# A change to a kernel

A Trainium2 kernel in raw Bass. Each change is traced through the code before it is run; then its result is given, and at the end why.

## The inputs

From the reference program:

~~~python
D_MODEL = 1024
BATCH = 1
SEQ = 256
DEPTH = 1
PLE_DIM = 256
SGU_CHUNK = 128
SGU_GROUPS = 8
SGU_WIDTH = D_MODEL
SGU_GROUP_DIM = SGU_WIDTH // SGU_GROUPS
ATT_HEADS = 16
HEAD_DIM = 64
ATT_WIDTH = ATT_HEADS * HEAD_DIM
MOBA_BLOCK = 256
MOBA_TOPK = 3
Q_CHUNK = 64
REL_BUCKETS = 32
REL_MAX_DIST = 1024
D_FF = 4 * D_MODEL
EPS = 1e-6
SPLITS = (SGU_WIDTH, SGU_WIDTH, ATT_WIDTH, ATT_WIDTH, ATT_WIDTH, D_MODEL, D_MODEL)
IN_COLS = sum(SPLITS)
_gather_blocks = jax.vmap(jax.vmap(lambda blocks, idx: blocks[idx]))
SSD_HEAD_DIM = 64
D_SSD = D_MODEL
SSD_HEADS = D_SSD // SSD_HEAD_DIM
SSD_GROUPS = 2
SSD_STATE = 128
CONV_K = 4
SSD_CHUNK = 128
CONV_CH = D_SSD + 2 * SSD_GROUPS * SSD_STATE
ATTN_HEAD_DIM = 64
D_ATTN = D_MODEL
ATTN_Q_HEADS = D_ATTN // ATTN_HEAD_DIM
ATTN_KV_HEADS = 2
Q_PER_KV = ATTN_Q_HEADS // ATTN_KV_HEADS
D_KV = ATTN_KV_HEADS * ATTN_HEAD_DIM
WINDOW = 128
ATTN_SCALE = ATTN_HEAD_DIM ** -0.5
D_MIX = D_SSD + D_ATTN
MOE_GROUPS = 8
TOP_K = 2
def setup_inputs(seed=0):
    out = dict(first_inputs(seed))
    for name, value in second_inputs(seed + 1).items():
        if name != "x":
            out[name + "_2"] = value
    return out
def setup_inputs(seed=0):
    import zlib
    import numpy as np
    out = dict(_drawn_inputs(seed))
    spreads = {}
    factors = {'ln_v_g': 3.988,
     'ln_v_b': 6.666,
     'norm_ple_g': 5.083,
     'conv_b_2': 2.727,
     'd_skip_2': 6.491,
     'ssd_norm_2': 3.778,
     'attn_sinks_2': 5.111,
     'attn_norm_2': 2.793,
     'norm_ffn_2': 4.178,
     'norm_final_2': 2.818}
    for name, (base, spread) in spreads.items():
        noise = np.random.default_rng([zlib.crc32(name.encode()), seed]).standard_normal(out[name].shape)
        drawn = base * np.exp(spread * noise) if base else spread * noise
        out[name] = __import__('jax').numpy.asarray(drawn.astype(out[name].dtype))
    for name, factor in factors.items():
        out[name] = (out[name] * factor).astype(out[name].dtype)
    return out
~~~

## The kernel

This version passes the check below. Parts that the changes do not touch are left out, as marked.

~~~python
from contextlib import ExitStack
import math
import numpy as np
import concourse.bass as bass
from concourse import mybir
F32 = mybir.dt.float32
F32R = mybir.dt.float32r
I32 = mybir.dt.int32
ALU = mybir.AluOpType
ACT = mybir.ActivationFunctionType
AX_X = mybir.AxisListType.X
P = 128
D = 1024
S = 256
MT = S // P
KT = D // P
# ... lines 17 to 25 left out
NE, EG = 64, 8
# ... lines 27 to 34 left out
Q_SCALE = DH ** -0.5
# ... lines 36 to 59 left out
def program(nc, x_in, p_in, norm_mix_g, w_in, w_sgu, b_sgu, ln_v_g, ln_v_b, rel_bias, w_out, norm_ffn_g,
# ... lines 61 to 81 left out
    with ExitStack() as ctx:
        def sb(name, shape, dt=F32):
            return ctx.enter_context(nc.sbuf_tensor(name, shape, dt))
        def sem(name):
            return ctx.enter_context(nc.semaphore(name))
# ... lines 87 to 96 left out
        h_hi, heT, pick_r, pick_g, put, gates_seen, hT = in_turn(
            [("h_hi", [P, KT, S], F32R)],
            [("heT", [P, 4, P], F32), ("pick", [P, MT, 4, SLOTS], F32R), ("pick_g", [P, MT, 4, SLOTS], F32),
             ("put", [P, MT, P], F32R), ("gates_seen", [P, S], F32)],
            [("hT", [P, KT, S], F32)])
        hid_hi, hid_lo, t_hi, t_lo, xeT, _, h_e, y_lo, y_hi, areas = in_turn(
            [("hid_hi", [P, FT, S], F32R), ("hid_lo", [P, FT, S], F32R)],
            [("t_hi", [P, MT, D], F32R), ("t_lo", [P, MT, D], F32R), ("xeT", [P, KT, 2, P], F32),
             ("routing", [P, 2048 + 512], F32), ("h_e", [P, FE], F32), ("y_lo", [P, D], F32R), ("y_hi", [P, D], F32R)],
            [("areas", [P, 10, 2048], F32)])
        x = sb("x", [P, MT, D])
        soft = sb("soft", [P, 2, 384])
        softT = sb("softT", [P, 2, 384])
        cols = sb("cols", [P, NROWS + KT])
        ident = sb("ident", [P, P])
        upper = sb("upper", [P, P])
        above = sb("above", [P, P])
        ones = sb("ones", [P, P])
        one = sb("one", [P, 2])
        ffn_scale, mix_scale = sb("ffn_scale", [P, MT]), sb("mix_scale", [P, MT])
        window = sb("window", [P, S])
        table = sb("table", [BUCKETS + 1, HEADS])
        stats = sb("stats", [P, 16])
        peak = sb("peak", [P, 4, 2])
        head_sum = sb("head_sum", [P, 4, 4])
# ... lines 122 to 127 stand in the diff
        iota = sb("iota", [P, SLOTS])
        count_i = sb("count_i", [P, NE + 1], I32)
        iota_i = count_i[:, 0:SLOTS]
        def area(n, k=1):
            return areas[:, n:n + k, :].rearrange("p a n -> p (a n)")
        def rows_area(n):
            return area(n).rearrange("p (m c) -> p m c", m=MT)
        def cols_area(n, tiles=KT):
            return area(n, tiles * S // 2048).rearrange("p (k t) -> p k t", k=tiles)
        xn = rows_area(9)
        v_rows, u_rows, qT, kT, va, sga, sgb, yb = (rows_area(0), rows_area(1), cols_area(2), cols_area(3),
                                                   rows_area(4), rows_area(5), rows_area(6), rows_area(9))
        bias = area(7, 2).rearrange("p (h j) -> p h j", h=HEADS)
        w_s = area(7)[:, 0:1024].rearrange("p (g s) -> p g s", g=GROUPS)
        w_sT = area(7)[:, 1024:2048].rearrange("p (g s) -> p g s", g=GROUPS)
        small_rows, final_rows = area(5)[0:NROWS, 0:P], area(5)[0:KT, P:2 * P]
        ln_vecs = rows_area(4)
        hid = area(9)
        final_g = area(8)[:, 0:D]
        xg = rows_area(7)
        p_rows = area(8)[:, 1024:1536].rearrange("p (m c) -> p m c", m=MT)
        pT_hi, pT_lo = hid_hi[:, 0:2, :], hid_lo[:, 0:2, :]
        p_proj = rows_area(9)
        gate_rows = rows_area(5)
        q2T, xraw, xc, sz = (cols_area(0), area(1, 2)[:, 0:CT * (S + TAPS - 1)].rearrange("p (c t) -> p c t", c=CT),
                             area(3, 2)[:, 0:CT * S].rearrange("p (c t) -> p c t", c=CT), rows_area(5))
        scale_row = area(6)[:, 0:S]
        xtok, xdt, y, att = rows_area(6), rows_area(7), rows_area(8), rows_area(9)
        k2T = area(4)[:, 1024:1536].rearrange("p (g t) -> p g t", g=2)
        v2 = area(4)[:, 1536:1792].rearrange("p (m c) -> p m c", m=MT)
        b_tok = area(4)[:, 1792:2048].rearrange("p (g n) -> p g n", g=2)
        dt_cols = area(3)[0:HEADS, 0:S]
        decay = area(1).rearrange("p (h l) -> p h l", h=HEADS)
        state = area(2)[:, 0:1024]
# ... lines 162 to 170 stand in the diff
        logits = area(3)[:, 0:144].rearrange("p (m e) -> p m e", m=MT)
        one_hot = area(3)[:, 1100:1100 + 768].rearrange("p (n m e) -> p n m e", n=6, m=MT)
        marks, above_b, ones_b = (area(3)[:, 1100 + 128 * n:1100 + 128 * n + 64].bitcast(mybir.dt.bfloat16) for n in range(3))
        marks = marks.rearrange("p (m e) -> p m e", m=MT)
        def routing(at, *dims):
# ... lines 176 to 178 left out
            return area(3)[:, at:at + n].rearrange(spec, m=MT, **dict(zip(letters, dims)))
        tops, below, firsts, chosen = routing(144, 9), routing(162, 9, EG), routing(306, 9), routing(324, 9, EG)
        rest, tops2, below2, firsts2, chosen2 = (routing(468, 9, EG), routing(612, 9), routing(630, 9, EG), routing(774, 9),
# ... lines 182 to 187 stand in the diff
                                                                sem("bucket_loaded"), sem("heads_loaded"))
        dtw_loaded, router_loaded, line_stored, bias_loaded = (sem("dtw_loaded"), sem("router_loaded"),
                                                               sem("line_stored"), sem("bias_loaded"))
        gains_loaded, out_stored = sem("gains_loaded"), sem("out_stored")
# ... lines 192 to 208 left out
        merged, x_ready, hid_squared, hid_rounded, hid_ready = (sem("merged"), sem("x_ready"), sem("hid_squared"),
# ... lines 210 to 216 left out
        sums_made, sums_ready, cb_made, cb_ready = sem("sums_made"), sem("sums_ready"), sem("cb_made"), sem("cb_ready")
        end_exp, seg_made, seg_ready, decay_exp, decay_ready = sem("end_exp"), sem("seg_made"), sem("seg_ready"), sem("decay_exp"), sem("decay_ready")
# ... lines 219 to 226 stand in the diff
        gated, upped, silu_ready, he_ready = sem("gated"), sem("upped"), sem("silu_ready"), sem("he_ready")
        he_turned, heT_ready, put_turned, put_ready = sem("he_turned"), sem("heT_ready"), sem("put_turned"), sem("put_ready")
# ... lines 229 to 232 left out
        out_ready = sem("out_ready")
# ... lines 234 to 237 left out
            def link(ins):
                count[0] += 1
                ins.then_inc(step, 1)
                eng.wait_ge(step, count[0])
# ... lines 242 to 263 left out
        TURNS = [(xn, "norm_mix_g"), (yb, None), (x, "norm_ffn_g"), (x, "norm_ple_g"),
                 (x, "norm_mix_2"), (att, "attn_norm"), (y, "ssd_norm"), (x, "norm_ffn_2")]
        T_MIX, T_MERGED, T_FFN, T_PLE, T_MIX2, T_ATT, T_SSD, T_FFN2 = range(8)
        X_MLP, X_PLE, X_OUT1, X_MIX2, X_MOE = 4, 8, 10, 14, 18
# ... lines 268 to 276 left out
        def _(sp):
            sp.dma_start(x[:, :, :], x_in[0].rearrange("(m p) c -> p m c", p=P)).then_inc(x_loaded, 16)
            def load_rows():
# ... lines 280 to 283 left out
                for name, (first, n) in ROWS.items():
# ... lines 285 to 293 left out
                    sp.dma_start(small_rows[first:first + n], src).then_inc(rows_loaded, 16)
            for q in range(2 * NP):
# ... lines 296 to 303 left out
                if q == 1:
                    sp.dma_start(table[0:BUCKETS, :], rel_bias).then_inc(table_loaded, 16)
                    sp.dma_start(area(6)[0:BUCKETS + 1, 0:LINE], bucket_of_line).then_inc(bucket_loaded, 16)
                    sp.dma_start(w_s, w_sgu[0].rearrange("g t s -> t g s")).then_inc(ws_loaded, 16)
                if q == 3:
                    sp.dma_start(ln_vecs[:, 0, :], ln_v_g.to_broadcast([P, D])).then_inc(ln_loaded, 16)
                    sp.dma_start(ln_vecs[:, 1, :], ln_v_b.to_broadcast([P, D])).then_inc(ln_loaded, 16)
                if q == 11:
                    for n, v in enumerate((dt_bias, a_log, d_skip, attn_sinks)):
                        sp.dma_start(heads4[:, n, :], v.to_broadcast([P, HEADS])).then_inc(heads_loaded, 16)
# ... lines 314 to 343 left out
            sp.wait_ge(marks_done, 1)
# ... lines 345 to 352 left out
            for m in range(MT):
                sp.wait_ge(out_ready, m + 1)
                sp.dma_start(out[0, P * m:P * m + P, :], xn[:, m, :]).then_inc(out_stored, 16)
            sp.wait_ge(out_stored, 16 * MT)
        @block.gpsimd
        def _(pool):
# ... lines 359 to 384 left out
            pool.dma_start(final_g, norm_final_g.rearrange("(a n) -> a n", a=1).to_broadcast([P, D])).then_inc(final_loaded, 16)
            pool.dma_start(p_rows, p_in[0, 0].rearrange("(m p) c -> p m c", p=P)).then_inc(p_loaded, 16)
            for half in range(2):
                at = slice(512 * half, 512 * half + 512)
                pool.wait_ge(x_ready, X_MLP + 2 * half + 2)
                if half == 0:
                    pool.wait_ge(final_loaded, 16)
                nc.gpsimd.tensor_tensor(xg[:, :, at], x[:, :, at], final_g[:, at].unsqueeze(1).to_broadcast([P, MT, 512]),
# ... lines 393 to 395 left out
            for m in range(MT):
                nc.gpsimd.tensor_scalar(x[:, m, :], xg[:, m, :], stats[:, 8 + m:9 + m], 1.0, ALU.mult, ALU.mult).then_inc(x_ready, 1)
            nc.gpsimd.memset(xraw[:, :, 0:TAPS - 1], 0.0).then_inc(pads_zero, 1)
            pool.wait_ge(row_ready, 1)
            for j in range(3):
                pool.wait_ge(emptied_a, emptied("a", AT["xbc", j]))
# ... lines 402 to 425 stand in the diff
            act_ = nc.scalar.activation
            def sum_squares(src, n, squared, first=0):
                for i in range(D // n):
                    part = slice(n * i, n * i + n)
                    last = act_(squared[:, 0, part], src[:, 0, part], ACT.Square,
                                accum_out=stats[:, first + i:first + i + 1])
# ... lines 432 to 435 left out
            def norm(t, n_stats):
                norms[0] += 1
                act.wait_ge(mean_ready, norms[0])
                act_(stats[:, 4:4 + n_stats], stats[:, 4:4 + n_stats], ACT.Sqrt).then_inc(root_ready, 1)
# ... lines 440 to 445 left out
            def turn(t, places=range(4)):
                _, gain = TURNS[t]
# ... lines 448 to 463 left out
            def empty(kind, j):
                p = AT[kind, j]
                act.wait_ge(panel_done, p + 1)
                for b, engine in enumerate(EMPTIED_BY[kind]):
                    if engine != "a":
                        continue
                    bank = banks[pair_of(p) + b]
# ... lines 471 to 479 left out
                    elif kind in ("q", "k", "q2"):
                        dst = {"q": qT, "k": kT, "q2": q2T}[kind][:, 4 * j + 2 * b:4 * j + 2 * b + 2, :]
                        ins = act_(dst.rearrange("p k t -> p (k t)"), bank[:, :], ACT.Copy,
                                   scale=1.0 if kind == "k" else Q_SCALE)
# ... lines 484 to 497 left out
            def hidden(j):
                for b in range(2):
                    act.wait_ge(hid_squared, 2 * j + b + 1)
                    at = 1024 * (j % 2) + 512 * b
                    act_(hid_hi[:, 4 * j + 2 * b:4 * j + 2 * b + 2, :].rearrange("p k t -> p (k t)"), hid[:, at:at + 512],
                         ACT.Copy).then_inc(hid_rounded, 1)
# ... lines 504 to 511 left out
            def head_turned(n):
# ... lines 513 to 515 left out
                act_(softT[:, n % 2, :], banks[6 + n % 2][:, 0:384], ACT.Copy).then_inc(softT_ready, 1)
            act.wait_ge(consts_made, 1)
            norm_x(x_loaded, 16, xn)
            act_(xn[:, 1, :], x[:, 1, :], ACT.Copy, scale=stats[:, 9:10]).then_inc(xn_a, 1)
# ... lines 520 to 528 left out
            act_(stats[:, 14:16], stats[:, 14:16], ACT.Sqrt).then_inc(v_root, 1)
# ... lines 530 to 558 left out
            act_(pT_hi.rearrange("p k t -> p (k t)"), banks[0][:, :], ACT.Copy).then_inc(pT_rounded, 1)
# ... lines 560 to 562 left out
            for half in range(2):
                for m in range(MT):
                    act_(p_proj[:, m, 512 * half:512 * half + 512], banks[2 * half + m][:, :], ACT.Copy).then_inc(p_kept, 1)
# ... lines 566 to 574 left out
            act_(dtw_hi[:, :, :], dtw[:, :, :], ACT.Copy).then_inc(dtw_rounded, 1)
# ... lines 576 to 584 left out
            act.wait_ge(x_ready, X_PLE)
# ... lines 586 to 590 left out
            act_(stats[:, 4:8], stats[:, 4:8], ACT.Sqrt).then_inc(root_ready, 2)
# ... lines 592 to 598 left out
            act_(dts[:, 2], dts[:, 1], ACT.Exp, scale=-1.0).then_inc(dt_exp, 1)
# ... lines 600 to 622 left out
            for b in (1, 3):
                act.wait_ge(x_turned, b + 1)
                act_(xtok[:, b // 2, 512:1024], banks[b][:, :], ACT.Copy).then_inc(xtok_a, 1)
# ... lines 626 to 635 left out
            act_(state[:, 0:512], banks[0][:, :], ACT.Copy)
            act_(state[:, 512:1024], banks[1][:, :], ACT.Copy).then_inc(state_ready, 1)
# ... lines 638 to 645 left out
            for half in range(2):
                turn(T_FFN2, (2 * half + 1,))
                for m in range(MT):
                    part = slice(512 * half, 512 * half + 512)
                    last = act_(rows_area(2)[:, m, part], x[:, m, part], ACT.Square,
                                accum_out=stats[:, 2 * half + m:2 * half + m + 1])
            last.then_inc(squares, 1)
# ... lines 653 to 667 stand in the diff
                act_(h_e[:, :], banks[2][:, :], ACT.Silu).then_inc(silu_ready, 1)
                if odd and not last:
                    gather(couple + 1, 0)
                act.wait_ge(he_turned, i + 1)
                act_(heT[:, :, :].rearrange("p c s -> p (c s)"), banks[2][:, :], ACT.Copy).then_inc(heT_ready, 1)
                act.wait_ge(put_turned, i + 1)
                if not first:
                    act.wait_ge(ye_d, i)
                act_(gates_seen[:, :], banks[3][:, 0:S], ACT.Copy, accum_out=gate_of_slot).then_inc(gate_kept, 1)
                if odd and not last:
                    gather(couple + 1, 1)
                act.wait_ge(gate_kept, i + 1)
                act.wait_ge(downed, i + 1)
                for half in range(2):
                    act_(y_hi[:, 512 * half:512 * half + 512], banks[half][:, :], ACT.Copy, scale=gate_of_slot).then_inc(ye_a, 1)
            gather(0, 0)
            gather(0, 1, 2)
            experts(0, 0, first=True)
            experts(0, 1)
            act.wait_ge(marks_done, 1)
# ... lines 688 to 703 left out
            act.wait_ge(x_ready, X_MOE)
# ... lines 705 to 707 left out
        def _(pe):
# ... lines 709 to 723 left out
            def product(psum, a, a_at, b, b_at, start, stop, shared=False):
                for n, (i, j) in enumerate(((0, 0), (0, 1), (1, 0))):
                    last = mm(psum, a[i][a_at], b[j][b_at], start=(start and n == 0), stop=(stop and n == 2),
                              skip_group_check=shared)
# ... lines 728 to 769 left out
            def scores(n, q, k, k_tile):
# ... lines 771 to 774 left out
                bank = banks[4 + n % 2]
                mm(bank[:, 0:S], q[r, head // 2, P:S], k[r, k_tile, :], start=True, stop=True)
                mm(bank[:, S:S + P], q[r, head // 2, 0:P], k[r, k_tile, 0:P], start=True, stop=True).then_inc(scored, 1)
# ... lines 778 to 784 left out
            def values(n, v, c0):
                pe.wait_ge(softT_ready, n + 1)
                bank, b = banks[6 + n % 2], n % 2
                mm(bank[:, 384:448], softT[:, b, 256:384], v[:, 0, c0:c0 + DH], start=True, stop=True)
                mm(bank[:, 448:512], softT[:, b, 0:128], v[:, 0, c0:c0 + DH], start=True, stop=False)
                mm(bank[:, 448:512], softT[:, b, 128:256], v[:, 1, c0:c0 + DH], start=False, stop=True).then_inc(heads_out, 1)
# ... lines 791 to 793 left out
            turn_tile(banks[4][:, NROWS:NROWS + KT], final_rows, ident[0:KT, 0:KT]).then_inc(rows_turned, 1)
# ... lines 795 to 851 left out
            for j in range(8):
# ... lines 853 to 870 left out
                for k in range(KT):
                    if k % 4 == 0:
                        pe.wait_ge(w_ready, 2 * p + k // 4 + 1)
                    if j == 7 and k == 4:
                        pe.wait_ge(p_kept, 4)
                        pe.wait_ge(x_ready, 2)
# ... lines 877 to 884 left out
            pe.wait_ge(x_ready, X_MLP)
# ... lines 886 to 892 left out
            pe.wait_ge(x_ready, X_MLP + 2)
# ... lines 894 to 898 left out
            pe.wait_ge(x_ready, X_PLE)
# ... lines 900 to 1023 left out
            pe.wait_ge(x_ready, X_OUT1 + 2)
# ... lines 1025 to 1027 left out
            def route(half):
                pe.wait_ge(hT_d, 4 * T_FFN2 + half + 1)
                pe.wait_ge(hT_a, 4 * T_FFN2 + half + 1)
                for m in range(MT):
                    for k in range(4 * half, 4 * half + 4):
                        last = mm(banks[m][:, 0:72], hT[:, k, P * m:P * m + P], routerw[:, k, :], start=(k == 0), stop=(k == KT - 1))
                return last
            route(0)
            pe.wait_ge(x_ready, X_MIX2)
            turn(T_FFN2, (2, 3))
            route(1).then_inc(routed, 1)
# ... lines 1039 to 1041 left out
            pe.wait_ge(marks_ready, 1)
            pe.wait_ge(flags_made, 2)
            ranks = banks[3]
            mm(ranks[:, 0:NE], above_b, marks[:, 0, :], start=True, stop=True)
            mm(ranks[:, NE:2 * NE], ones_b, marks[:, 0, :], start=True, stop=False)
# ... lines 1047 to 1061 stand in the diff
                        for y in (y_hi, y_lo):
                            last = mm(banks[4 + 2 * m + half][:, :], put[:, m, :], y[:, 512 * half:512 * half + 512],
                                      start=False, stop=False)
                last.then_inc(scattered, 1)
            def experts(couple, odd, first_one=False, last_one=False):
                i = 2 * couple + odd
                pe.wait_ge(xe_a, 2 * couple + 2)
                pe.wait_ge(xe_d, 2 * couple + 2)
                for w, bank, done in (("gate", banks[2], gated), ("up", banks[3], upped)):
                    if w == "up" and not first_one:
                        pe.wait_ge(put_ready, i)
                    for e in range(2):
                        if w == "gate":
                            pe.wait_ge(pair_landed["odd_gate" if odd else w, e], 16 * (couple + 1))
                        else:
                            pe.wait_ge(pair_landed[w, e], 16 * (i + 1))
                    for k in range(KT):
                        for e in range(2):
                            last = mm(bank[SLOTS * e:SLOTS * e + SLOTS, :], xeT[:, k, odd, SLOTS * e:SLOTS * e + SLOTS],
                                      expert_panel(w, e, odd)[:, k, :], start=(k == 0), stop=(k == KT - 1))
# ... lines 1082 to 1085 left out
                if odd and not last_one:
                    pe.wait_ge(picked, couple + 2)
# ... lines 1088 to 1094 left out
                pe.wait_ge(picked_g, couple + 1)
# ... lines 1096 to 1099 left out
                if odd and not last_one:
                    pe.wait_ge(xe_a, 2 * couple + 3)
                    pe.wait_ge(xe_d, 2 * couple + 3)
                    gather(couple + 1, 1)
# ... lines 1104 to 1106 left out
                if odd and not last_one:
                    pe.wait_ge(xe_a, 2 * couple + 4)
                    pe.wait_ge(xe_d, 2 * couple + 4)
# ... lines 1110 to 1114 left out
                            last = mm(banks[half][SLOTS * e:SLOTS * e + SLOTS, :], heT[:, c, SLOTS * e:SLOTS * e + SLOTS],
                                      expert_panel("down", e, odd)[:, c, 512 * half:512 * half + 512],
                                      start=(c == 0), stop=(c == 3))
# ... lines 1118 to 1126 stand in the diff
                with pe.Fori(1, PAIRS // 2 - 1) as j:
                    experts(first + j, 0)
                    experts(first + j, 1)
                final = first + (PAIRS // 2 - 1)
                experts(final, 0)
                experts(final, 1, last_one=True)
                pe.wait_ge(put_ready, 2 * final + 2)
# ... lines 1134 to 1141 stand in the diff
            rest_of_pass(0)
            with pe.If(fullest > SLOTS):
                with pe.Fori(1, PASSES) as r:
# ... lines 1145 to 1150 left out
        def _(dve):
            link = linker(dve, dve_step)
            tt, ts, stt = nc.vector.tensor_tensor, nc.vector.tensor_scalar, nc.vector.scalar_tensor_tensor
            copy, recip = nc.vector.tensor_copy, nc.vector.reciprocal
            norms = [0]
            def sum_squares(src, n, squared, first=1):
                for i in range(D // n):
                    part = slice(n * i, n * i + n)
                    last = nc.vector.tensor_tensor_reduce(squared[:, 1, part], src[:, 1, part], src[:, 1, part], 1.0, 0.0,
                                                          ALU.mult, ALU.add, stats[:, first + i:first + i + 1])
                link(last)
            def rstd(n_stats, width, in_halves=False):
                norms[0] += 1
                dve.wait_ge(squares, norms[0])
                if in_halves:
                    link(tt(stats[:, 0:n_stats], stats[:, 0:n_stats], stats[:, n_stats:2 * n_stats], ALU.add))
                ts(stats[:, 4:4 + n_stats], stats[:, 0:n_stats], 1.0 / width, EPS, ALU.mult, ALU.add).then_inc(mean_ready, 1)
                dve.wait_ge(root_ready, norms[0])
                recip(stats[:, 8:8 + n_stats], stats[:, 4:4 + n_stats]).then_inc(rstd_ready, 1)
                dve.wait_ge(rstd_ready, norms[0])
            def turn(t, places=range(4)):
                _, gain = TURNS[t]
# ... lines 1173 to 1194 left out
            def hidden(j, next_split):
# ... lines 1196 to 1200 left out
                for b in range(2):
# ... lines 1202 to 1205 left out
                    tt(rest, part, rounded, ALU.subtract).then_inc(hid_ready, 1)
            def empty(kind, j):
                p = AT[kind, j]
                dve.wait_ge(panel_done, p + 1)
                for b, engine in enumerate(EMPTIED_BY[kind]):
                    if engine != "d":
                        continue
                    bank = banks[pair_of(p) + b]
# ... lines 1214 to 1229 left out
            def head_scores(n):
                b, h, bank = n % 2, n % HEADS, banks[4 + n % 2]
# ... lines 1232 to 1236 left out
                if n < HEADS:
                    tt(soft[:, b, 0:S], bank[:, 0:S], mask, ALU.add)
                    tt(soft[:, b, S:384], bank[:, S:384], own, ALU.add).then_inc(scores_taken, 1)
                else:
                    stt(soft[:, b, 0:S], bank[:, 0:S], mix_scale[:, 1:2], mask, ALU.mult, ALU.add)
                    stt(soft[:, b, S:384], bank[:, S:384], mix_scale[:, 0:1], own, ALU.mult, ALU.add).then_inc(scores_taken, 1)
# ... lines 1243 to 1249 left out
            def head_output(n, dst):
# ... lines 1251 to 1256 left out
                bank = banks[6 + b]
                ts(dst[:, 0, DH * h:DH * h + DH], bank[:, 384:448], head_sum[:, n % 4, 3:4], None, ALU.mult)
                ts(dst[:, 1, DH * h:DH * h + DH], bank[:, 448:512], head_sum[:, n % 4, 2:3], None, ALU.mult).then_inc(heads_kept, 1)
# ... lines 1260 to 1263 left out
            ts(xn[:, 0, :], x[:, 0, :], stats[:, 8:9], None, ALU.mult).then_inc(xn_d, 1)
            dve.wait_ge(rows_turned, 1)
            copy(cols[:, :], banks[4][:, 0:NROWS + KT]).then_inc(cols_ready, 1)
            dve.wait_ge(cols_ready, 1)
            both_gains = cols[:, ROWS["norm_mix_2"][0]:ROWS["norm_mix_2"][0] + KT]
            tt(both_gains, both_gains, cols[:, NROWS:NROWS + KT], ALU.mult).then_inc(mix_gain, 1)
# ... lines 1270 to 1274 left out
            copy(soft[0:HEADS, :, :].rearrange("p a b -> p (a b)")[:, 0:LINE], banks[5][0:HEADS, :]).then_inc(line_copied, 1)
            dve.wait_ge(ws_turned, 1)
            copy(w_sT[:, 0:4, :].rearrange("p g t -> p (g t)"), banks[6][:, :])
            copy(w_sT[:, 4:8, :].rearrange("p g t -> p (g t)"), banks[7][:, :]).then_inc(wsT_ready, 1)
# ... lines 1279 to 1287 left out
            ts(stats[:, 14:16], stats[:, 14:16], 1.0 / D, EPS, ALU.mult, ALU.add).then_inc(v_mean, 1)
# ... lines 1289 to 1357 left out
            def add_mlp(half):
                dve.wait_ge(panel_done, AT["ff2", 6 + half] + 1)
                for m in range(MT):
                    part = x[:, m, 512 * half:512 * half + 512]
                    stt(part, banks[4 + 2 * m + half][:, :], ffn_scale[:, m:m + 1], part, ALU.mult, ALU.add).then_inc(x_ready, 1)
# ... lines 1363 to 1369 left out
            dve.wait_ge(x_ready, X_MLP)
# ... lines 1371 to 1374 left out
            tt(dtw_lo[:, :, :], dtw[:, :, :], dtw_hi[:, :, :], ALU.subtract).then_inc(dtw_ready, 1)
            def add_ple(half):
# ... lines 1377 to 1379 left out
                for m in range(MT):
                    dve.wait_ge(emptied_a, emptied("a", AT["pg", half]) - 1 + m)
                    link(tt(gate_rows[:, m, at], gate_rows[:, m, at], p_proj[:, m, at], ALU.mult))
                    tt(x[:, m, at], x[:, m, at], gate_rows[:, m, at], ALU.add).then_inc(x_ready, 1)
# ... lines 1384 to 1390 left out
            dve.wait_ge(x_ready, X_PLE)
# ... lines 1392 to 1400 left out
            ts(stats[:, 6:8], stats[:, 6:8], 1.0 / D, EPS, ALU.mult, ALU.add).then_inc(mean_ready, 2)
# ... lines 1402 to 1407 left out
            copy(scale_row, banks[5][:, 0:S]).then_inc(row_ready, 1)
# ... lines 1409 to 1419 left out
            stt(dts[:, 1], dts[:, 0], -1.0, dts[:, 0], ALU.mult, ALU.max).then_inc(dt_in, 1)
            ts(neg_sink[:, :], heads4[:, 3, :], -1.0, None, ALU.mult).then_inc(sink_ready, 1)
            dve.wait_ge(sink_ready, 1)
            dve.wait_ge(dt_exp, 1)
            ts(dts[:, 3], dts[:, 2], 1.0, None, ALU.add).then_inc(dt_in, 1)
# ... lines 1425 to 1468 left out
            for b in (0, 2):
                dve.wait_ge(x_turned, b + 1)
                copy(xtok[:, b // 2, 0:512], banks[b][:, :]).then_inc(xtok_d, 1)
# ... lines 1472 to 1484 left out
            tt(dts[:, 7, 0], dts[:, 14, 0], dts[:, 6, 0], ALU.subtract).then_inc(sums_ready, 1)
            dve.wait_ge(cb_made, 1)
            tt(cbm.rearrange("p m g l -> p (m g) l"), banks[1][:, :].rearrange("p (n l) -> p n l", n=4),
               upper[:, :].unsqueeze(1).to_broadcast([P, 4, P]), ALU.mult).then_inc(cb_ready, 1)
# ... lines 1489 to 1502 left out
            def decays(n):
# ... lines 1504 to 1506 left out
                tt(part, part, cbm[:, m, q // 2:q // 2 + 1, :].to_broadcast([P, 4, P]), ALU.mult).then_inc(decay_ready, 1)
# ... lines 1508 to 1543 left out
            dve.wait_ge(x_ready, X_OUT1)
            for half in range(2):
                dve.wait_ge(panel_done, NP - 1 + half)
                for m in range(MT):
                    part = x[:, m, 512 * half:512 * half + 512]
                    tt(part, banks[4 + 2 * m + half][:, :], part, ALU.add).then_inc(x_ready, 1)
# ... lines 1550 to 1552 left out
            dve.wait_ge(routed, 1)
            for m in range(MT):
                last = ts(logits[:, m, :], banks[m][:, 0:72], stats[:, 8 + m:9 + m], None, ALU.mult)
# ... lines 1556 to 1559 left out
            row = lambda v: v.rearrange("p m g -> p (m g)")
            every = [P, MT * 9, EG]
            order = iota[:, 0:EG].unsqueeze(1).to_broadcast(every)
            def first_of(values, top, under, first, one):
                link(nc.vector.tensor_reduce(row(top), rows(values), AX_X, ALU.max))
                link(tt(rows(under), rows(values), row(top).unsqueeze(2).to_broadcast(every), ALU.is_lt))
                link(stt(rows(under), rows(under), 1000.0, order, ALU.mult, ALU.add))
                link(nc.vector.tensor_reduce(row(first), rows(under), AX_X, ALU.min))
                link(tt(rows(one), order, row(first).unsqueeze(2).to_broadcast(every), ALU.is_equal))
            first_of(scores, tops, below, firsts, chosen)
            group_one, best, second = chosen[:, :, 0, :], chosen[:, :, experts_only, :], chosen2[:, :, experts_only, :]
            link(stt(rows(rest), rows(chosen), -3e38, rows(scores), ALU.mult, ALU.add))
            first_of(rest, tops2, below2, firsts2, chosen2)
            in_group = group_one.unsqueeze(3).to_broadcast([P, MT, EG, EG])
            both = rest[:, :, experts_only, :]
            link(tt(rows(rest), rows(chosen), rows(chosen2), ALU.add))
            tt(marks.rearrange("p m (g e) -> p m g e", g=EG), both, in_group, ALU.mult).then_inc(marks_ready, 1)
            tt(steps, tops2[:, :, experts_only], tops[:, :, experts_only], ALU.subtract)
            tt(from_top, scores[:, :, 0, :], tops[:, :, 0:1].to_broadcast([P, MT, EG]), ALU.subtract).then_inc(route_max, 1)
            place = one_hot[:, 4]
            dve.wait_ge(marks_ready, 1)
# ... lines 1581 to 1590 stand in the diff
                link(recip(gate_one, gate_sum))
                link(ts(gate_two, step_exp, 1.0, None, ALU.add))
                link(recip(gate_two, gate_two))
                link(tt(gate_two, gate_two, gate_one.to_broadcast([P, MT, EG]), ALU.mult))
                link(tt(step_exp, step_exp, gate_two, ALU.mult))
                by = lambda v: v.unsqueeze(3).to_broadcast([P, MT, EG, EG])
                of_best, of_second = below[:, :, experts_only, :], below2[:, :, experts_only, :]
                link(tt(of_best, best, by(gate_two), ALU.mult))
                link(tt(of_second, second, by(step_exp), ALU.mult))
                link(tt(rows(below), rows(below), rows(below2), ALU.add))
                link(tt(one_hot[:, 3].rearrange("p m (g e) -> p m g e", g=EG), of_best, in_group, ALU.mult))
            slots4 = iota[:, :].unsqueeze(1).unsqueeze(1).to_broadcast([P, MT, 4, SLOTS])
            def choose(couple, at_pair, first=False):
                if not first:
                    dve.wait_ge(gathered, 4 * couple)
                    dve.wait_ge(picked_g, couple)
                at = bass.ds(at_pair * 4, 4)
                tt(pick_r[:, :, :, :], slots4, place[:, :, at].unsqueeze(3).to_broadcast([P, MT, 4, SLOTS]), ALU.is_equal).then_inc(picked, 1)
            def choose_gates(couple, at_pair):
                at = bass.ds(at_pair * 4, 4)
                dve.wait_ge(picked, couple + 1)
# ... lines 1612 to 1618 stand in the diff
                    choose(couple + 1, at_pair + 1)
                dve.wait_ge(silu_ready, i + 1)
                dve.wait_ge(upped, i + 1)
                tt(h_e[:, :], banks[3][:, :], h_e[:, :], ALU.mult).then_inc(he_ready, 1)
                if odd and not last:
                    gather(couple + 1, 0)
                    gather(couple + 1, 1)
                    dve.wait_ge(put_turned, i + 1)
                    choose_gates(couple + 1, at_pair + 1)
                dve.wait_ge(gate_kept, i + 1)
                if not first:
                    dve.wait_ge(scattered, i)
                ts(put[:, :, :].rearrange("p m t -> p (m t)"), banks[3][:, 0:S], 0.0, None, ALU.is_gt).then_inc(put_ready, 1)
                dve.wait_ge(downed, i + 1)
                for half in range(2):
                    dve.wait_ge(ye_a, 2 * i + half + 1)
                    last_part = stt(y_lo[:, 512 * half:512 * half + 512], banks[half][:, :], gate_of_slot,
# ... lines 1636 to 1644 stand in the diff
            fullest = dve.value_load(count_i[0:1, NE:NE + 1], min_val=0, max_val=S)
            with dve.Fori(1, PAIRS // 2 - 1) as j:
                experts(j, j, 0)
# ... lines 1648 to 1650 left out
            with dve.If(fullest > SLOTS):
                for r in range(1, PASSES):
                    couples = PAIRS // 2
                    ts(place, place, -float(SLOTS), None, ALU.add).then_inc(moved, 1)
                    dve.wait_ge(moved, r)
                    choose(r * couples, 0)
                    gather(r * couples, 0)
                    gather(r * couples, 1, 3)
# ... lines 1659 to 1665 left out
            for b in range(4):
                part = x[:, b // 2, 512 * (b % 2):512 * (b % 2) + 512]
                tt(part, banks[4 + b][:, :], part, ALU.add).then_inc(x_ready, 1)
            dve.wait_ge(x_ready, X_MOE)
# ... lines 1670 to 1676 stand in the diff
        'attn_norm_2', 'w_out_2', 'norm_ffn_2', 'w_router_group_2', 'w_router_expert_2', 'w_gate_2', 'w_up_2',
        'w_down_2', 'norm_final_2']
# ... lines 1679 to 1701 left out
~~~

## The check

Each version is built for the chip and then run in the instruction-level simulator with its race detector on. The run must end, and the outputs must be finite and agree with the reference within bounds. A version can fail by a data race, a semaphore race, a deadlock, NaN or inf, wrong values, a read of memory that it has not written, or a refusal by the build. The simulator fills memory that was never written with NaN and refuses most reads of bytes that still belong to an earlier tile.

## Change 1, to the kernel above

~~~diff
--- before.py
+++ after.py
@@ -122,6 +122,7 @@
         sink_e = sb("sink_e", [P, 4, 2])
         heads4 = sb("heads4", [P, 4, HEADS])
         neg_sink = sb("neg_sink", [P, HEADS])
+        moe_gain = sb("moe_gain", [P, KT])
         dtw_hi, dtw_lo = sb("dtw_hi", [P, KT, HEADS], F32R), sb("dtw_lo", [P, KT, HEADS], F32R)
         dts_all = sb("dts_all", [P, 16 * MT * HEADS])
         dtw = dts_all[:, 0:KT * HEADS].rearrange("p (k h) -> p k h", k=KT)
@@ -162,9 +163,8 @@
         xde = area(2)[:, 1024:2048]
         cbm = sb("cbm_all", [P, 512])[:, :].rearrange("p (m g l) -> p m g l", m=MT, g=2)
         dts = dts_all[:, :].rearrange("p (n m h) -> p n m h", n=16, m=MT)
-        t_all = rows_area(1)
         zeros = area(4)[:, 0:256].bitcast(mybir.dt.bfloat16)
-        gains = rows_area(5)
+        final_gain = area(5)[:, D:2 * D]
         routerw = area(4)[:, 512:512 + KT * (EG + NE)].rearrange("p (k n) -> p k n", k=KT)
         pick = pick_r[:, :, :, :].bitcast(F32)
         gate_of_slot = stats[:, 0:1]
@@ -182,6 +182,10 @@
                                                  routing(792, 9, EG))
         steps, from_top, step_exp, group_exp = routing(936, EG), routing(952, EG), routing(968, EG), routing(984, EG)
         gate_sum, gate_one, gate_two = routing(1000, 1), routing(1002, 1), routing(1004, EG)
+        def by_row(t):
+            return t.rearrange("t (k p) -> t k p", k=KT)
+        def by_column(row):
+            return row.rearrange("t (p k) -> t k p", k=KT)
         banks = [ctx.enter_context(nc.psum_tensor(f"bank{b}", [P, 512], F32)) for b in range(8)]
         x_loaded, p_loaded, rows_loaded, ws_loaded = sem("x_loaded"), sem("p_loaded"), sem("rows_loaded"), sem("ws_loaded")
         ln_loaded, table_loaded, bucket_loaded, heads_loaded = (sem("ln_loaded"), sem("table_loaded"),
@@ -219,8 +223,8 @@
         diag_made, diag_taken, xde_ready, state_made, state_ready, off_made = (sem("diag_made"), sem("diag_taken"), sem("xde_ready"),
                                                                                sem("state_made"), sem("state_ready"), sem("off_made"))
         y_gated, att_ready, wo2_done = sem("y_gated"), sem("att_ready"), sem("wo2_done")
-        t_made, t_rounded, t_ready, routed, route_max, route_exp, marks_ready, ranks_made, marks_done = (
-            sem("t_made"), sem("t_rounded"), sem("t_ready"), sem("routed"), sem("route_max"), sem("route_exp"), sem("marks_ready"), sem("ranks_made"), sem("marks_done"))
+        t_rounded, t_ready, routed, route_max, route_exp, marks_ready, ranks_made, marks_done = (
+            sem("t_rounded"), sem("t_ready"), sem("routed"), sem("route_max"), sem("route_exp"), sem("marks_ready"), sem("ranks_made"), sem("marks_done"))
         pair_landed = {(w, e): sem(f"{w}{e}_landed") for w in ("gate", "odd_gate", "up", "down")
                        for e in range(2)}
         picked, gathered, xe_a, xe_d = sem("picked"), sem("gathered"), sem("xe_by_scalar"), sem("xe_by_vector")
@@ -402,24 +406,13 @@
                 part = xraw[:, 4 * j:4 * j + 2, TAPS - 1:]
                 nc.gpsimd.tensor_tensor(part, part, scale_row.unsqueeze(1).to_broadcast([P, 2, S]), ALU.mult).then_inc(xbc_scaled, 1)
             pool.wait_ge(y_gated, 1)
-            pool.dma_start(gains[:, 0, :], norm_ffn_2.to_broadcast([P, D])).then_inc(gains_loaded, 16)
-            pool.dma_start(gains[:, 1, :], norm_final.rearrange("(a n) -> a n", a=1).to_broadcast([P, D])).then_inc(gains_loaded, 16)
+            pool.dma_start(moe_gain[:, :], norm_ffn_2[0].rearrange("(p k) -> p k", k=KT)).then_inc(gains_loaded, 16)
+            pool.dma_start(final_gain, norm_final.rearrange("(a n) -> a n", a=1).to_broadcast([P, D])).then_inc(gains_loaded, 16)
             pool.dma_start(routerw[:, :, 0:EG], columns(w_router_group, 0, EG)).then_inc(router_loaded, 16)
             pool.dma_start(routerw[:, :, EG:], columns(w_router_expert, 0, NE)).then_inc(router_loaded, 16)
             nc.gpsimd.memset(area(4)[:, 0:256], 0.0).then_inc(zeros_made, 1)
             nc.gpsimd.tensor_copy(above_b, above[:, :]).then_inc(flags_made, 1)
             nc.gpsimd.tensor_copy(ones_b, ones[:, :]).then_inc(flags_made, 1)
-            pool.wait_ge(gains_loaded, 32)
-            for half in range(2):
-                pool.wait_ge(x_ready, X_OUT1 + 2 * half + 2)
-                for m in range(MT):
-                    to, row, gain = (v.rearrange(order, k=KT)[:, :, 64 * half:64 * half + 64]
-                                     for v, order in ((t_all[:, m, :], "t (k p) -> t k p"), (x[:, m, :], "t (p k) -> t k p"),
-                                                      (gains[:, 0, :], "t (p k) -> t k p")))
-                    nc.gpsimd.tensor_tensor(to, row, gain, ALU.mult).then_inc(t_made, 1)
-            for m in range(MT):
-                pool.wait_ge(t_rounded, m + 1)
-                nc.gpsimd.tensor_tensor(t_lo[:, m, :], t_all[:, m, :], t_hi[:, m, :].bitcast(F32), ALU.subtract).then_inc(t_ready, 1)
         @block.scalar
         def _(act):
             link = linker(act, act_step)
@@ -653,15 +646,17 @@
             norm(T_FFN2, MT)
             act.wait_ge(rstd_ready, norms[0])
             for m in range(MT):
-                act.wait_ge(t_made, 3 + m)
-                link(act_(t_all[:, m, :], t_all[:, m, :], ACT.Copy, scale=stats[:, 8 + m:9 + m]))
-                act_(t_hi[:, m, :], t_all[:, m, :], ACT.Copy).then_inc(t_rounded, 1)
+                act_(by_row(t_hi[:, m, :]), by_column(x[:, m, :]), ACT.Copy, scale=stats[:, 8 + m:9 + m]).then_inc(t_rounded, 1)
+            act.wait_ge(gains_loaded, 32)
             act.wait_ge(route_max, 1)
             act_(step_exp, steps, ACT.Exp)
             act_(group_exp, from_top, ACT.Exp).then_inc(route_exp, 1)
             def gather(couple, half, bank=0):
                 act.wait_ge(gathered, 4 * couple + 2 * half + 1)
-                act_(xeT[:, 4 * half:4 * half + 2].rearrange("p k o s -> p (k o s)"), banks[bank][:, :], ACT.Copy).then_inc(xe_a, 1)
+                for k in (4 * half, 4 * half + 1):
+                    last = act_(xeT[:, k].rearrange("p o s -> p (o s)"), banks[bank][:, S * (k % 2):S * (k % 2) + S], ACT.Copy,
+                                scale=moe_gain[:, k:k + 1])
+                last.then_inc(xe_a, 1)
             def experts(couple, odd, first=False, last=False):
                 i = 2 * couple + odd
                 act.wait_ge(gated, i + 1)
@@ -1047,15 +1042,19 @@
             mm(ranks[:, NE:2 * NE], above_b, marks[:, 1, :], start=False, stop=True)
             mm(ranks[:, 2 * NE:3 * NE], ones_b, marks[:, 0, :], start=True, stop=False)
             mm(ranks[:, 2 * NE:3 * NE], ones_b, marks[:, 1, :], start=False, stop=True).then_inc(ranks_made, 1)
-            def gather(couple, half, first_bank=0):
+            def gathering(half, first_bank, parts_of_t):
                 for b in range(2):
                     for k in range(4 * half + 2 * b, 4 * half + 2 * b + 2):
-                        for m in range(MT):
-                            for t in (t_hi, t_lo):
+                        for t in parts_of_t:
+                            for m in range(MT):
                                 last = mm(banks[first_bank + b][:, S * (k % 2):S * (k % 2) + S], t[:, m, P * k:P * k + P],
                                           pick_r[:, m, :, :].rearrange("p e s -> p (e s)"),
-                                          start=(m == 0 and t is t_hi), stop=(m == 1 and t is t_lo))
-                    last.then_inc(gathered, 1)
+                                          start=(m == 0 and t is t_hi and k % 2 == 0), stop=(m == 1 and t is t_lo and k % 2 == 1),
+                                          skip_group_check=True)
+                    if t_lo in parts_of_t:
+                        last.then_inc(gathered, 1)
+            def gather(couple, half):
+                gathering(half, 0, (t_hi, t_lo))
             def scatter(i):
                 for m in range(MT):
                     for half in range(2):
@@ -1118,9 +1117,13 @@
                 last.then_inc(downed, 1)
             def start_pass(first):
                 pe.wait_ge(picked, first + 1)
-                gather(first, 0)
+                pe.wait_ge(t_rounded, MT)
+                gathering(0, 0, (t_hi,))
                 pe.wait_ge(marks_done, 1)
-                gather(first, 1, 2)
+                gathering(1, 2, (t_hi,))
+                pe.wait_ge(t_ready, MT)
+                gathering(0, 0, (t_lo,))
+                gathering(1, 2, (t_lo,))
                 experts(first, 0, first_one=True)
                 experts(first, 1)
             def rest_of_pass(first):
@@ -1134,8 +1137,6 @@
                 pe.wait_ge(ye_a, 4 * final + 4)
                 pe.wait_ge(ye_d, 2 * final + 2)
                 scatter(2 * final + 1)
-            pe.wait_ge(t_rounded, MT)
-            pe.wait_ge(t_ready, MT)
             start_pass(0)
             pe.wait_ge(marks_done, 1)
             fullest = pe.value_load(count_i[0:1, NE:NE + 1], min_val=0, max_val=S)
@@ -1581,10 +1582,16 @@
             dve.wait_ge(ranks_made, 1)
             ranks = banks[3]
             link(stt(place, ranks[:, 0:2 * NE].rearrange("p (m e) -> p m e", m=MT), 1.0, marks, ALU.add, ALU.mult))
-            def finish_routing():
+            def count_tokens():
                 link(nc.vector.tensor_reduce(gate_sum[:, 0, :], ranks[:, 2 * NE:3 * NE], AX_X, ALU.max))
                 copy(count_i[:, 0:NE], ranks[:, 2 * NE:3 * NE])
                 copy(count_i[:, NE:NE + 1], gate_sum[:, 0, :]).then_inc(marks_done, 1)
+            def rest_of_t():
+                for m in range(MT):
+                    dve.wait_ge(t_rounded, m + 1)
+                    stt(by_row(t_lo[:, m, :]), by_column(x[:, m, :]), stats[:, 8 + m:9 + m], by_row(t_hi[:, m, :].bitcast(F32)),
+                        ALU.mult, ALU.subtract).then_inc(t_ready, 1)
+            def finish_routing():
                 dve.wait_ge(marks_done, 1)
                 dve.wait_ge(route_exp, 1)
                 link(nc.vector.tensor_reduce(gate_sum[:, :, 0], group_exp, AX_X, ALU.add))
@@ -1612,7 +1619,10 @@
                 tt(pick_g[:, :, :, :], pick, one_hot[:, 3][:, :, at].unsqueeze(3).to_broadcast([P, MT, 4, SLOTS]), ALU.mult).then_inc(picked_g, 1)
             def gather(couple, half, bank=1):
                 dve.wait_ge(gathered, 4 * couple + 2 * half + 2)
-                copy(xeT[:, 4 * half + 2:4 * half + 4].rearrange("p k o s -> p (k o s)"), banks[bank][:, :]).then_inc(xe_d, 1)
+                for k in (4 * half + 2, 4 * half + 3):
+                    last = ts(xeT[:, k].rearrange("p o s -> p (o s)"), banks[bank][:, S * (k % 2):S * (k % 2) + S],
+                              moe_gain[:, k:k + 1], None, ALU.mult)
+                last.then_inc(xe_d, 1)
             def experts(couple, at_pair, odd, first=False, last=False):
                 i = 2 * couple + odd
                 if not odd and not last:
@@ -1636,9 +1646,12 @@
                                     y_hi[:, 512 * half:512 * half + 512].bitcast(F32), ALU.mult, ALU.subtract)
                 last_part.then_inc(ye_d, 1)
             choose(0, 0, True)
-            finish_routing()
+            count_tokens()
+            rest_of_t()
+            dve.wait_ge(gains_loaded, 32)
             gather(0, 0)
             gather(0, 1, 3)
+            finish_routing()
             choose_gates(0, 0)
             experts(0, 0, 0, first=True)
             experts(0, 0, 1)
@@ -1670,7 +1683,7 @@
             sum_squares(x, D, xn)
             rstd(MT, D)
             for m in range(MT):
-                stt(xn[:, m, :], x[:, m, :], stats[:, 8 + m:9 + m], gains[:, 1, :], ALU.mult, ALU.mult).then_inc(out_ready, 1)
+                stt(xn[:, m, :], x[:, m, :], stats[:, 8 + m:9 + m], final_gain, ALU.mult, ALU.mult).then_inc(out_ready, 1)
 _INS = ['x', 'p', 'norm_mix_g', 'w_in', 'w_sgu_spatial', 'b_sgu_spatial', 'ln_v_g', 'ln_v_b', 'rel_bias', 'w_out',
         'norm_ffn_g', 'w_ff1', 'w_ff2', 'norm_ple_g', 'w_ple_gate', 'w_ple_proj', 'norm_final_g', 'norm_mix_2',
         'w_in_2', 'conv_w_2', 'conv_b_2', 'dt_bias_2', 'a_log_2', 'd_skip_2', 'ssd_norm_2', 'attn_sinks_2',
~~~

### Trace

1. The diff, hunk by hunk.
 - Adds `moe_gain` [128, 8] F32.
 - Drops `t_all` (area 1); `gains` shrinks to `final_gain`, area 5 columns 1024 to 2047.
 - Adds the views `by_row` and `by_column`.
 - Drops semaphore `t_made`.
 - Pool: loads `moe_gain` and `final_gain`; its two `t_made`/`t_ready` loops and the waits with them go.
 - ScalarE: writes `t_hi` straight from `x`; waits `gains_loaded`; `gather` scales per k.
 - TensorE: `gathering`, with one start per bank, may split the hi and lo parts. `start_pass` takes the `t_rounded` and `t_ready` waits.
 - VectorE: `finish_routing` is split, `rest_of_t` writes `t_lo`, `gather` scales per k, the calls are reordered, and the last `stt` reads `final_gain`.

2. Feature order. Does the gain meet the right feature? `by_row` gives output column 128k+p, and `by_column` gives input column 8p+k. So `t_hi[:, m, 128k+p]` holds x column 8p+k times the rstd. The gather's stationary operand is `t[:, m, P * k:P * k + P]`, so PSUM partition p of tile k is feature 8p+k. `moe_gain` loads `"(p k) -> p k"`, that is element 8p+k at [p, k]. The old pool product indexed its gain the same way. `norm_ffn_2` broadcast to [P, D] before, so it has a leading 1 and `[0]` leaves D elements. The indices agree.

3. Overlay. `in_turn` places the second group over `areas`: `t_hi` fills floats 0 to 2047 (area 0), `t_lo` area 1, `xeT` (8*2*128 = 2048) area 2, routing area 3 and 512 floats of area 4. With `h_e` at 512 floats (four tiles of 128), `y_lo` is area 4 from 1024 and `y_hi` area 5 columns 0 to 1023. `final_gain` begins at column 1024 of area 5, so `y_hi` cannot overwrite it. These are the bytes the old `gains[:, 1, :]` held.

4. Who may still use areas 0 and 1? The old guard was the pool's `x_ready` wait through `t_made`. ScalarE now writes `t_hi` after `act.wait_ge(rstd_ready, norms[0])`. That rstd needs `squares`, which sums all of `x` after the output projection. VectorE itself adds that projection after `panel_done` NP-1 and NP, so TensorE has passed its earlier readers of areas 0 and 1. VectorE's `t_lo` write additionally waits `t_rounded`. ScalarE's own squares went to area 2, not to these. The removed pool guard is replaced by this chain.

5. `t_lo` values. `rest_of_t` computes x*rstd minus `t_hi`, reading `t_hi` through a F32 bitcast after `t_rounded` reaches 1, then 2. `stats[:, 8:10]` was written by VectorE and waited on inside `rstd`. The next `rstd` is the final one, after the experts. `accum_out=gate_of_slot` touches column 0 only. Both SBUF tensor inputs start at partition 0, so the different-quadrant hang in the Trainium skill's VectorE page is not met. Does anything write `x` meanwhile? The next writer is the VectorE addition after the experts, later on the same queue and after it has waited `t_rounded`.

6. PSUM bits. Half 0, bank 0: k=0, m=0, `t_hi` has start. The Trainium skill's PSUM page says that clears the whole 2 KiB bank over the written quadrants; the output has 128 partitions, so all four. k=0, m=1 adds into columns 0 to 255. k=1, m=0 has no start and finds columns 256 to 511 clear, so it overwrites; m=1 adds. Bank 1 starts at k=2, half 1 at k=4 and k=6. In the split form, `gathering(0, 0, (t_lo,))` carries no start, and bits remain set, so lo adds onto hi. Does TensorE put another matmul into banks 0 to 3 in between? `start_pass` shows only gatherings. A middle call, `gather(couple + 1, 1)`, runs both parts per k with one start per bank; same arithmetic. The bank scheme holds.

7. Bank reuse at the first pass. Logits in banks 0 and 1 are read by VectorE long before `choose` raises `picked`, which TensorE awaits. Bank 3 holds `ranks`; `gathering(1, 2, (t_hi,))` follows `marks_done`, raised by the last copy of `count_tokens`, behind both reads of `ranks` on VectorE's strict FIFO queue. That order stays.

8. Counts of `gathered`. `t_lo in parts_of_t` is false for the hi calls, so they raise nothing. The lo calls raise 1, 2, then 3, 4. ScalarE waits 1 (bank 0) and 3 (bank 2); VectorE waits 2 (bank 1) and 4 (bank 3). Each bank is complete at its value, and the engine reading it is the only one there. For couple 1 the values are 5 to 8 and `choose` waits 4. Totals are unchanged.

9. Deadlock question. VectorE: `choose` (picked 1), `count_tokens` (marks_done), `rest_of_t` waits ScalarE's `t_rounded`. ScalarE raises that after `rstd_ready`, before waiting `gains_loaded` and `route_max`; `route_max` was raised earlier by VectorE. TensorE takes `picked`, `t_rounded` 2, `marks_done`, `t_ready` 2, then raises `gathered`. ScalarE raises `route_exp` before its first gather wait, so `finish_routing` after the VectorE gathers is served. TensorE's first experts need `xe_a` and `xe_d` of 2, both raised before VectorE's `finish_routing`. No cycle. Later passes find `t_rounded`, `t_ready` and `marks_done` already satisfied.

10. Moved routing tail. `count_tokens` writes `gate_sum[:, 0, :]`; `finish_routing` overwrites `gate_sum` after its `marks_done` wait. Its operands lie in area 3; the gathers now in front write area 2. `pick_g` still follows `finish_routing`, and `value_load` still follows a `marks_done` wait. Closed.

11. Gather evacuation. Source columns `S * (k % 2)` are 0 to 255 and 256 to 511 for the even and odd k, matching step 6. Each `xeT[:, k]` holds 256 floats. The increment sits on the second of two instructions on one strict FIFO engine. `moe_gain` is a [P, 1] operand in SBUF, legal beside a PSUM input on either engine.

12. Gain loads. Two DMAs add 16 each; both readers await the full 32, so no partial sum can satisfy them. VectorE's wait also precedes its `final_gain` read. Pool drops its own wait and reads neither buffer. `moe_gain` is aliased by nothing, and its 32 bytes per partition are small.

13. Weighing. No fault was reached. The riskiest new access is the odd-k matmul without start, with hi and lo separated by other banks; it is closed by the whole-bank clear of `start=(m == 0 and t is t_hi and k % 2 == 0)`. The next risk, VectorE's `t_lo` write to area 1, is closed by `dve.wait_ge(t_rounded, m + 1)` and the projection waits before it. The forecast is a pass, with residual doubt in the left-out lines.

Verdict before the run: it passes the check (chance of passing: 86 in 100).

### Result

The version passed the check. It also gave the right result on a Trainium2 chip.

## Why change 1 passed

A near version read memory that it had not written, or went out of bounds:

~~~text
RuntimeError: Attempt to read data for sbuf tensor areas (id: 26) accessed memory that's potentially conflicting with
  - y_hi (line 92, 
~~~

From that version to this one:

~~~diff
--- before.py
+++ after.py
@@ -165,5 +165,5 @@
         dts = dts_all[:, :].rearrange("p (n m h) -> p n m h", n=16, m=MT)
         zeros = area(4)[:, 0:256].bitcast(mybir.dt.bfloat16)
-        final_gain = area(5)[:, 0:D]
+        final_gain = area(5)[:, D:2 * D]
         routerw = area(4)[:, 512:512 + KT * (EG + NE)].rearrange("p (k n) -> p k n", k=KT)
         pick = pick_r[:, :, :, :].bitcast(F32)
~~~

The place most easily broken is the surviving gain row. The experts write `("y_hi", [P, D], F32R)`, which `in_turn` lays over `areas`. Summing that group: `t_hi`, `t_lo` and `xeT` take 2048 floats each, the routing entry 2048 + 512, `h_e` 512 (it receives a whole bank) and `y_lo` 1024. So `y_hi` begins at 10240 = 5 * 2048, that is area 5, columns 0 to 1023.

`final_gain` is loaded before the experts and read after them by the last `stt`. `final_gain = area(5)[:, D:2 * D]` puts it at columns 1024 to 2047, the bytes of the old `gains[:, 1, :]`. ScalarE's writes to `y_hi` therefore miss it.

The near version differs only in `area(5)[:, 0:D]`, exactly `y_hi`'s bytes. Its run stopped on a read of `areas` conflicting with `y_hi`; the read is likely that final `stt`, since the message does not name it.

The rule comes from the message and the check's statement: most reads, through this tensor, of bytes that still belong to another tensor are refused. On a chip the near version was not run; by the code's order the row would hold the experts' `y_hi` values instead of the gain.

The trace in hindsight. The forecast was right. Step 3 decided it: it placed `y_hi` at area 5 columns 0 to 1023 and the gain at 1024, the very point on which the near version fails.

Step 7 is false in "both reads of `ranks`": VectorE reads it three times, for `place`, in the `tensor_reduce` and in the copy to `count_i`. All three precede the copy that raises `marks_done`, so its closure stands. Step 9 is false in "both raised before VectorE's `finish_routing`": that holds for `xe_d`, while ScalarE raises `xe_a` with no order against `finish_routing`; it waits for nothing in `finish_routing` before that, so there is still no cycle.

Step 13 ranked the odd-k matmul as the riskiest access; no run shown breaks that line. Step 4 rested partly on left-out lines; the passing run settles that for the simulator, and the correct chip result shows no harm there.

To carry over. When a change shrinks or moves a buffer inside an overlaid region, add up the offsets of every tensor sharing it and check that none written between its load and its last read covers its bytes.
